# A change to a kernel

A Trainium2 kernel in Tile. Each change is traced through the code before it is run; then its result is given, and at the end why.

## The inputs

From the reference program:

~~~python
D_MODEL = 1024
BATCH = 1
SEQ = 2048
DEPTH = 1
DEC_BATCH = 8
DEC_SEQ = 16
PAST_LEN = 1024
CHUNK = 64
A_HEADS = 8
A_HEAD_DIM = 64
A_WIDTH = A_HEADS * A_HEAD_DIM
A_BAND_CHUNKS = 8
A_WINDOW = A_BAND_CHUNKS * CHUNK
A_BAND = A_WINDOW + CHUNK
MAX_REL = 256
B_HEADS = 4
B_HEAD_DIM = 64
B_WIDTH = B_HEADS * B_HEAD_DIM
CONV_W = 4
C_WIDTH = D_MODEL - A_WIDTH - B_WIDTH
C_GROUP = 16
C_GROUPS = C_WIDTH // C_GROUP
C_STATE = 64
D_FF = 4 * D_MODEL
IN_SIZES = (A_WIDTH, A_WIDTH, A_WIDTH, 3 * B_WIDTH, B_HEADS, B_HEADS, B_WIDTH, C_WIDTH)
IN_WIDTH = 3 * A_WIDTH + 4 * B_WIDTH + 2 * B_HEADS + C_WIDTH
DN_ALPHA = (2.0 * DEPTH) ** 0.25
DN_BETA = (8.0 * DEPTH) ** -0.25
LN_EPS = 1e-5
RMS_EPS = 1e-6
NEG_INF = -1e30
kernel_name = 'hymba_streaming_encoder_step'
_first_inputs = setup_inputs
_narrow_inputs = setup_inputs
~~~

The reference program's inputs, by name, type and shape:

~~~text
x_prompt: float32 [1, 2048, 1024]
x_sample: float32 [8, 16, 1024]
cache_a_k: float32 [1, 8, 512, 8, 64]
cache_a_v: float32 [1, 8, 512, 8, 64]
state_b_conv: float32 [1, 8, 3, 768]
state_b_ssm: float32 [1, 8, 4, 64, 64]
state_c_re: float32 [1, 8, 16, 64]
state_c_im: float32 [1, 8, 16, 64]
w_in: float32 [1, 1024, 2824]
a_rel_bias: float32 [1, 8, 513]
b_conv_w: float32 [1, 4, 768]
b_conv_b: float32 [1, 768]
b_a_log: float32 [1, 4]
b_dt_bias: float32 [1, 4]
b_norm_w: float32 [1, 64]
c_a_re: float32 [1, 16, 64]
c_a_im: float32 [1, 16, 64]
c_log_dt: float32 [1, 16]
c_b_re: float32 [1, 16, 64, 16]
c_b_im: float32 [1, 16, 64, 16]
c_c_re: float32 [1, 16, 16, 64]
c_c_im: float32 [1, 16, 16, 64]
c_d: float32 [1, 16, 16]
c_glu_w: float32 [1, 256, 256]
c_glu_b: float32 [1, 256]
w_out: float32 [1, 1024, 1024]
ln1_g: float32 [1, 1024]
ln1_b: float32 [1, 1024]
w_up: float32 [1, 1024, 4096]
b_up: float32 [1, 4096]
w_down: float32 [1, 4096, 1024]
ln2_g: float32 [1, 1024]
ln2_b: float32 [1, 1024]
~~~

## The kernel

This version passes the check below. Parts that the changes do not touch are left out, as marked.

~~~python
import math
from contextlib import ExitStack
import numpy as np
import concourse.bass as bass
import concourse.tile as tile
from concourse import mybir
F32 = mybir.dt.float32
F32R = mybir.dt.float32r
BF16 = mybir.dt.bfloat16
I32 = mybir.dt.int32
AF = mybir.ActivationFunctionType
OP = mybir.AluOpType
AX = mybir.AxisListType
PSUM = bass.MemoryType.PSUM
DM = 1024
# ... lines 16 to 19 left out
PARTS = ((0, 768, ((0, 384), (384, 384))),
# ... lines 21 to 24 left out
HPITCH = 8 * (16 * 128 + 16)
NDIAG = 4
# ... lines 27 to 31 left out
class K:
    def __init__(self, nc, tc, A):
        self.nc, self.tc, self.A = nc, tc, A
        self.es = ExitStack()
    def pool(self, name, bufs, space=None, es=None, side=None):
        kw = {"space": space} if space is not None else {}
        if side:
            kw["side"] = side
        if space != bass.MemoryType.DRAM:
            kw["reuse_waits"] = "tile"
        return (es or self.es).enter_context(self.tc.tile_pool(name=name, bufs=bufs, **kw))
    def split(self, hi, lo, src):
        nc = self.nc
        nc.scalar.copy(hi, src)
        nc.vector.tensor_tensor(lo, src, hi.bitcast(F32), OP.subtract)
    def mm3(self, out, lh, ll, rh, rl, first, last):
        mm = self.nc.tensor.matmul
        mm(out, lh, rh, start=first, stop=False)
        mm(out, lh, rl, start=False, stop=False)
        mm(out, ll, rh, start=False, stop=last)
    def ld(self, pool, name):
        t = pool.tile(list(self.A[name].shape), F32, name="ld_" + name)
        self.nc.sync.dma_start(t, self.A[name])
        return t
    def run(self, upto=99):
        nc, A = self.nc, self.A
        with self.es:
            self.cst = self.pool("cst", 1)
            self.dram = self.pool("dram", 1, bass.MemoryType.DRAM)
            d = self.dram
            def parts(name, rows):
                return [d.tile([rows, T], F32, name=f"{name}{j}") for j, (_, T, _) in enumerate(PARTS)]
            self.bT = parts("bT", 768)
            TA = (512, 512, 512, 640)
            self.qT, self.kT = ([d.tile([512, T], F32, name=f"{n}{j}") for j, T in enumerate(TA)]
                                for n in ("qT", "kT"))
            self.gT = parts("gT", 256)
            self.vS = [d.tile([T, 512], F32, name=f"vS{j}") for j, T in enumerate(TA)]
            self.baS = [d.tile([T, 8], F32, name=f"baS{j}") for j, (_, T, _) in enumerate(PARTS)]
            self.aD = d.tile([NDIAG, 4 * HPITCH], F32, name="aD")
            self.gD = d.tile([NTILE, 4, 128], F32, name="gD")
            self.tD = d.tile([2, NDIAG, 4 * HPITCH], F32, name="tD")
# ... lines 74 to 78 left out
            self.x1 = d.tile([NT, DM], F32, name="x1")
            self.ident = self.ld(self.cst, "c_ident")
# ... lines 81 to 96 left out
    def merge(self, *streams):
        now = [[0.0, i, g, p] for i, (g, p) in enumerate(streams)]
        while now:
            s = min(now)
            try:
                s[0] += next(s[2]) * s[3]
            except StopIteration:
                now.remove(s)
    def mix(self, upto):
        nc, A = self.nc, self.A
        bes, ses = ExitStack(), ExitStack()
        self.bp = self.pool("bp", 3, PSUM, es=bes, side="right")
        self.brp = self.pool("brp", 1, PSUM, es=bes, side="right")
        self.pp = self.pool("pp", 2, PSUM, es=ses)
        self.s5p = self.pool("s5p", 2, PSUM, es=ses)
# ... lines 112 to 120 stand in the diff
            self.b_pools(bes)
            for i in range(12):
                next(dense)
                if i % 6 == 5:
                    self.parts_done += 1
                for _ in range(PACE1):
# ... lines 127 to 133 stand in the diff
        nc.sync.dma_start(A["o_v"], self.vS[3])
        ses.close()
        bes.close()
    def deltanet(self):
        gates = -1
        def ready(t):
            return self.parts_done > min(t // 6, 2)
        for t in [0, 2, 4, 6, 8, 10, 16, 12, 14]:
# ... lines 142 to 147 left out
            blk = self.bw.tile([32 * n, 16, 16], F32, name="blk", tag="blk", bufs=2)
# ... lines 149 to 153 left out
            for x, (T, U) in zip(st, TU()):
                self.b_solve(x, T, U)
                o = self.bw.tile([128, 1, 4, 64], F32, name="o", tag="o", bufs=2)
# ... lines 157 to 163 left out
    def evac(self, dst, src, scale=None):
        self.nc.scalar.activation(dst, src, AF.Copy, scale=scale or 1.0)
# ... lines 166 to 181 left out
    def load_x(self, t0, groups):
        x = {}
        for z, (n0, n) in enumerate(groups):
# ... lines 185 to 192 left out
    def feat(self, idx, x, groups, out, by_group=False, w=None):
# ... lines 194 to 197 left out
        for m, z in todo:
            n = groups[z][1]
            ms = slice(m * 128, (m + 1) * 128)
# ... lines 201 to 204 left out
    def to_rows(self, dst, r0, c0, groups, scale=None):
        def out(m, z, ps):
# ... lines 207 to 209 left out
            self.nc.sync.dma_start(dst[r0 + m * 128:r0 + (m + 1) * 128, c0 + n0:c0 + n0 + n], st)
        return out
    def tok(self, src, nw, x, groups, out):
        w = self.weights(src, nw)
        for t in range(sum(n for _, n in groups) // 128):
            z, o = divmod(t, groups[0][1] // 128)
            ts = slice(o * 128, o * 128 + 128)
# ... lines 217 to 223 left out
    def project1(self, es):
# ... lines 225 to 228 left out
        for j, (t0, T, groups) in enumerate(PARTS):
            w = self.weights(A["w_inA"][0])
            x = self.load_x(t0, groups)
            def keep_u(m, z, ps):
# ... lines 233 to 235 left out
                nc.scalar.copy(up[m][:, 0:8, c0:c0 + n // 16], v[:, 7::-1])
# ... lines 237 to 269 left out
    def at(self, parts, t, rows=None):
        j, i = divmod(t, 6)
        return parts[j], slice(i * 128, i * 128 + 128)
    def at_a(self, parts, t):
        j = min(t // 4, 3)
        return parts[j], slice((t - 4 * j) * 128, (t - 4 * j) * 128 + 128)
    def rsqrt(self, pool, x, n, tag):
        V = self.nc.vector
# ... lines 278 to 286 left out
        for _ in range(3):
            V.tensor_tensor(s, cur, cur, OP.mult)
            V.tensor_tensor(s, s, xh, OP.mult)
            V.scalar_tensor_tensor(z, s, 1.5, cur, OP.add, OP.mult)
            cur = z
# ... lines 292 to 297 stand in the diff
        nc, A = self.nc, self.A
        V = nc.vector
        c = self.bc = self.pool("bc", 1, es=es, side="right")
# ... lines 301 to 307 stand in the diff
        self.ones = c.tile([128, 128], F32, name="ones")
        V.memset(self.ones, 1.0)
# ... lines 310 to 315 stand in the diff
            nc.gpsimd.memset(zb, 0.0)
            for t in range(NDIAG):
                for u in range(2):
                    nc.sync.dma_start(self.heads_ap(self.tD[u, t]), zb.rearrange("p (h i) -> p h i", h=4))
        def t4(name, *more):
# ... lines 321 to 327 left out
    def b_pools(self, es):
        self.bw = self.pool("bw", 1, es=es, side="right")
        self.bk = self.pool("bk", 3, es=es, side="right")
    def b_gates(self, j):
        nc = self.nc
        V, mm = nc.vector, nc.tensor.matmul
        t0, T, _ = PARTS[j]
        t0, n = t0 // 128, T // 128
        bw = self.bw
        sl = slice(t0, t0 + n)
        sh = [128, n, 4]
        ba = bw.tile([128, n, 8], F32, name="ba", tag="ba")
# ... lines 340 to 344 left out
        x, y, w = (bw.tile(sh, F32, name="bg" + q, tag="bg" + q) for q in "xyw")
        V.tensor_tensor(x, ba[:, :, 4:8], self.dtb.unsqueeze(1).to_broadcast(sh), OP.add)
# ... lines 347 to 351 left out
        V.tensor_scalar(w, w, 1.0, 1e-30, OP.subtract, OP.add)
# ... lines 353 to 356 left out
        V.tensor_tensor(g, g, self.nea.unsqueeze(1).to_broadcast(sh), OP.mult)
        ps = self.bp.tile([128, 512], F32, name="bps", tag="b", bufs=2)
# ... lines 359 to 363 left out
        mm(ps[:, 0:m], self.tri, gf[:, 0:m], start=True, stop=True)
        mm(ps[:, 128:128 + m], self.blk, gf[:, 0:m], start=True, stop=True)
        if j == 2:
            mm(ps[:, m:m + 4], self.tri16, gf[:, m:m + 4], start=True, stop=True)
            mm(ps[:, 128 + m:132 + m], self.blk16, gf[:, m:m + 4], start=True, stop=True)
        V.tensor_copy(fl(self.gc), ps[:, 0:4 * n])
        nc.scalar.activation(fl(self.egc), ps[:, 0:4 * n], AF.Exp)
        V.tensor_tensor(fl(self.kd), ps[:, 128:128 + 4 * n], fl(self.gc), OP.subtract)
# ... lines 372 to 374 left out
        gt = bw.tile([4 * n, 128], F32, name="gct", tag="gct")
        nc.scalar.activation(gt, pt[0:4 * n, 0:128], AF.Copy, scale=-1.0)
        nc.sync.dma_start(self.gD[sl].rearrange("t h i -> (t h) i"), gt)
        gs = bw.tile([128, m, 2], F32, name="gs", tag="gs")
        V.tensor_tensor(gs, gf[:, 0:m].unsqueeze(2).to_broadcast([128, m, 2]),
                        self.sel.unsqueeze(1).to_broadcast([128, m, 2]), OP.mult)
        ps = self.bp.tile([128, 512], F32, name="bps", tag="b", bufs=2)
        mm(ps[:, 0:2 * m], self.ones, gs.rearrange("p m c -> p (m c)"), start=True, stop=True)
        nc.scalar.activation(self.egt[:, t0:t0 + np_].rearrange("p t h c -> p (t h c)"), ps[:, 0:2 * m], AF.Exp)
        if j == 2:
            g16 = bw.tile([128, 4, 8], F32, name="g16", tag="g16")
            V.tensor_tensor(g16, self.g[:, 16].unsqueeze(2).to_broadcast([128, 4, 8]),
                            self.sel16.unsqueeze(1).to_broadcast([128, 4, 8]), OP.mult)
# ... lines 388 to 394 stand in the diff
        n = 1
        sam = t0 == 16
        bw, bk, bp = self.bw, self.bk, self.bp
        T = n * 128
# ... lines 399 to 401 left out
        s2 = bw.tile([128, 6, T], F32, name="s2", tag="s2")
        cv = bw.tile([128, 6, 8 if sam else 1, 3], F32, name="cv", tag="cv")
        for f in range(6):
            fr = slice(f * 128, (f + 1) * 128)
            if sam:
                cin = bw.tile([128, 8, 19], F32, name="cins", tag="cin", bufs=3)
# ... lines 408 to 412 left out
            else:
                cin = bw.tile([128, T + 3], F32, name="cin", tag="cin", bufs=3)
# ... lines 415 to 429 left out
            th = bw.tile([128, T], F32, name="th", tag="th", bufs=2)
            nc.scalar.activation(th, s2[:, f], AF.Tanh, scale=0.5)
            V.scalar_tensor_tensor(s2[:, f], th, 1.0, s2[:, f], OP.add, OP.mult)
        if sam:
# ... lines 434 to 436 left out
        qk = bw.tile([128, n, 8, 64], F32, name="qk", tag="qk", bufs=2)
        ss = bw.tile([128, n * 8], F32, name="ss", tag="ss", bufs=2)
        R = []
        for i in range(n):
            t = t0 + i
            ts = slice(i * 128, (i + 1) * 128)
# ... lines 443 to 445 left out
            nc.scalar.copy(qk[:, i], ps.rearrange("p (h d) -> p h d", h=8))
            sq = self.t2("sq").rearrange("p a (b d) -> p (a b) d", d=64)
# ... lines 448 to 452 left out
            r = bk.tile([128, 4, 128], F32, name="R", tag="R")
            V.tensor_tensor(r[:, :, 0:64], ps[:, 0:256].rearrange("p (h d) -> p h d", h=4),
                            self.hbeta[:, t].unsqueeze(2).to_broadcast([128, 4, 64]), OP.mult)
            R.append(r)
        V.tensor_scalar(ss, ss, 4e-6, None, OP.add)
        rn = self.rsqrt(bw, ss, n * 8, "bn").rearrange("p (t h) -> p t h", h=8)
        F = bw.tile([128, n, 6, 4], F32, name="F", tag="F", bufs=2)
        tt = slice(t0, t0 + n)
# ... lines 461 to 466 left out
        st = []
        for i in range(n):
            t = t0 + i
            def fb(j, m):
# ... lines 471 to 484 stand in the diff
            nc.gpsimd.tensor_tensor(as8(qdkb), qk[:, i], fb(2, 8), OP.mult)
            nc.gpsimd.tensor_tensor(R[i][:, :, 64:128], qk[:, i, 4:8], fb(4, 4), OP.mult)
            kd = bk.tile([128, 4, 64], F32, name="kdec", tag="kdec")
            V.tensor_tensor(kd, qk[:, i, 4:8], fb(5, 4), OP.mult)
            qknT = self.t2("qknT")
            qdT = bk.tile([128, 2, 128], F32, name="qdT", tag="qdT")
            kbT = bw.tile([128, 2, 128], F32, name="kbT", tag="kbT", bufs=2)
# ... lines 492 to 494 left out
            nc.scalar.copy(qknT, ps.rearrange("p (f t) -> p f t", f=4))
            ps = bp.tile([128, 512], F32, name="bps", tag="b", bufs=2)
            for f in range(4):
                nc.tensor.transpose(ps[:, f * 128:(f + 1) * 128], qdkb[:, f], self.ident)
# ... lines 499 to 519 stand in the diff
        nc = self.nc
        V = nc.vector
        bw = self.bw
        P = len(st) * 32
        Ti = bw.tile([P, 2, 16, 16], F32, name="Ti", tag="Ti", bufs=1)
        tp = bw.tile([P, 256], F32, name="tp", tag="tp")
        V.tensor_copy(Ti[:, 0], self.id16[:P])
        for j in range(15):
# ... lines 528 to 530 left out
            V.tensor_tensor(pr, blk[:, j, j + 1:16].unsqueeze(2).to_broadcast(sh),
                            Ti[:, 0, j:j + 1, 0:j + 1].to_broadcast(sh), OP.mult)
            V.tensor_tensor(Ti[:, 0, j + 1:16, 0:j + 1], Ti[:, 0, j + 1:16, 0:j + 1], pr, OP.subtract)
        V.tensor_copy(Ti[:, 1], Ti[:, 0].rearrange("p i j -> p j i"))
        def load():
            for i, s in enumerate(st):
                k = s["t"] % NDIAG
                TU = bw.tile([128, 2, 4, 128], F32, name="TU", tag="TU", bufs=3)
                for u in range(2):
                    nc.sync.dma_start(self.diag_ap(self.tD[u, k]), Ti[i * 32:(i + 1) * 32, u])
                    nc.sync.dma_start(TU[:, u], self.heads_ap(self.tD[u, k]))
                yield TU[:, 0], TU[:, 1]
        return load
    def b_solve(self, s, T, U):
        nc = self.nc
# ... lines 546 to 563 stand in the diff
        ws = bw.tile([128, 4, 64], F32, name="wsb", tag="wsb", bufs=2)
        V.tensor_copy(ws, px[:, :, 64:128])
        ps = bp.tile([128, 512], F32, name="bqs", tag="q", bufs=1)
        for p in range(2):
            nc.tensor.transpose(ps[:, p * 128:(p + 1) * 128],
                                ws[:, 2 * p:2 * p + 2].rearrange("p a d -> p (a d)"), self.ident)
        nc.scalar.copy(wT, ps[:, 0:256].rearrange("p (a t) -> p a t", a=2))
        s["X"], s["wT"] = R, wT
    def b_rec(self, st, o):
        nc = self.nc
        V, mm = nc.vector, nc.tensor.matmul
        S = self.S
        for i, s in enumerate(st):
            t, X, wT, qdT, qkT, kd = (s[k] for k in ("t", "X", "wT", "qdT", "qkT", "kd"))
            vn = self.bw.tile([128, 4, 64], F32, name="vn", tag="vn", bufs=2)
            for c in range(2):
                r = slice(c * 64, c * 64 + 64)
                ps = self.brp.tile([128, 512], F32, name="brs", tag="r")
                for p in range(2):
                    mm(ps[r, p * 128:(p + 1) * 128], wT[:, p, r], S[:, p], start=True, stop=True)
                V.tensor_tensor(vn[r], X[r, :, 0:64], ps[r, 0:256].rearrange("p (h e) -> p h e", h=4), OP.subtract)
                ps = self.brp.tile([128, 512], F32, name="brs", tag="r")
# ... lines 586 to 592 stand in the diff
                       vn[r, 2 * p:2 * p + 2].rearrange("p a d -> p (a d)"), start=True, stop=True)
                for h in range(4):
                    q = slice((h % 2) * 64, (h % 2) * 64 + 64)
                    V.scalar_tensor_tensor(S[q, h // 2, q], S[q, h // 2, q], self.egt[q, t, h, c:c + 1],
                                           ps[q, 256 + (h // 2) * 128 + q.start:256 + (h // 2) * 128 + q.stop],
                                           OP.mult, OP.add)
                nc.scalar.copy(o[r, i], ps[r, 0:256].rearrange("p (h e) -> p h e", h=4))
    def b_rec_sample(self, s, o):
        nc, A = self.nc, self.A
        V, mm = nc.vector, nc.tensor.matmul
        p_ = self.bw
        X, wT, qdT, qkT, kd = (s[k] for k in ("X", "wT", "qdT", "qkT", "kd"))
        def t4k(name):
            return p_.tile([128, 2, 4, 128], F32, name=name, tag="TU", bufs=3).rearrange("p a b c -> p (a b) c")
# ... lines 607 to 612 stand in the diff
                nc.gpsimd.memset(Sb, 0.0)
                nc.gpsimd.memset(xm, 0.0)
                for q in range(2):
                    r = slice(q * 64, q * 64 + 64)
                    V.tensor_copy(Sb[r, :, r], Sc[r, p])
                for b in range(8):
                    nc.gpsimd.tensor_copy(xm[:, b, b * 16:b * 16 + 16], src[:, p, b * 16:b * 16 + 16])
                for b in range(8):
# ... lines 621 to 627 stand in the diff
        V.tensor_tensor(vn, X[:, :, 0:64], ps[:, 0:256].rearrange("p (h e) -> p h e", h=4), OP.subtract)
        ps = self.brp.tile([128, 512], F32, name="brs", tag="r")
        through(ps, qdT, False)
        nc.scalar.copy(o[:, 0], ps[:, 0:256].rearrange("p (h e) -> p h e", h=4))
        for p in range(2):
            ps = self.brp.tile([128, 512], F32, name="brs", tag="r")
            for q in range(2):
                h = 2 * p + q
                r = slice(q * 64, q * 64 + 64)
                vm = self.t2("vm").rearrange("p a b -> p (a b)").rearrange("p (b e) -> p b e", b=8)
                V.tensor_tensor(vm, vn[:, h:h + 1].to_broadcast([128, 8, 64]),
                                self.sel16.unsqueeze(2).to_broadcast([128, 8, 64]), OP.mult)
                mm(ps[r], kd[:, h], vm.rearrange("p b e -> p (b e)"), start=True, stop=True)
                V.tensor_tensor(Sc[r, p], Sc[r, p], self.egt16[r, h].unsqueeze(2).to_broadcast([64, 8, 64]), OP.mult)
                V.tensor_tensor(Sc[r, p], Sc[r, p], ps[r].rearrange("p (b e) -> p b e", b=8), OP.add)
        nc.sync.dma_start(A["o_ss"], Sc)
    def b_out(self, t0, n, o):
        nc = self.nc
        V = nc.vector
        bw, bp = self.bw, self.bp
        T = n * 128
        of = o.rearrange("p t h e -> p (t h) e")
        sq = bw.tile([128, n * 4, 64], F32, name="osq", tag="po", bufs=4)
        nc.gpsimd.tensor_tensor(sq, of, of, OP.mult)
        ms = bw.tile([128, n * 4], F32, name="ms", tag="ms", bufs=2)
        V.tensor_reduce(ms, sq, AX.X, OP.add)
        V.tensor_scalar(ms, ms, 1.0 / 64, 1e-6, OP.mult, OP.add)
        rn = self.rsqrt(bw, ms, n * 4, "on")
        V.tensor_tensor(sq, of, rn.unsqueeze(2).to_broadcast([128, n * 4, 64]), OP.mult)
        g = bw.tile([128, 2, T], F32, name="gt", tag="po", bufs=4)
        gsrc, gs = self.at(self.gT, t0)
        gs = slice(gs.start, gs.start + T)
        nc.sync.dma_start(g, gsrc[:, gs].rearrange("(f p) t -> p f t", p=128))
        th = bw.tile([128, 2, T], F32, name="gth", tag="po", bufs=4)
        nc.scalar.activation(th, g, AF.Tanh, scale=0.5)
        V.scalar_tensor_tensor(g, th, 1.0, g, OP.add, OP.mult)
        ps = self.brp.tile([128, 512], F32, name="brs", tag="r")
# ... lines 665 to 670 left out
    def s5_setup(self):
        nc = self.nc
        V = nc.vector
        c = self.s5c
        tes = ExitStack()
        tp = self.pool("s5t", 1, es=tes, side="right")
        are, aim, ldt = self.ld(tp, "s5_are"), self.ld(tp, "s5_aim"), self.ld(tp, "s5_ldt")
        x1b, x2b = self.ld(tp, "s5_x1b"), self.ld(tp, "s5_x2b")
        self.x1c, self.x2c = self.ld(c, "s5_x1c"), self.ld(c, "s5_x2c")
        self.dI, self.h0 = self.ld(c, "s5_dI"), self.ld(c, "s5_h0")
        sg = self.ld(c, "c_sgn")
# ... lines 682 to 691 left out
        V.tensor_scalar(kk, kk, BIG, None, OP.subtract)
        c1 = 6.28125
        c2 = math.floor((2 * math.pi - c1) * 2 ** 21) / 2 ** 21
        c3 = float(np.float32(2 * math.pi - c1 - c2))
# ... lines 696 to 703 left out
        cs, sn = t16("cs"), t16("sn")
        V.tensor_tensor(cs, s, s, OP.mult)
        V.tensor_scalar(cs, cs, -2.0, 1.0, OP.mult, OP.add)
# ... lines 707 to 711 left out
        V.tensor_tensor(pr[:, 1], mag, cs, OP.mult)
# ... lines 713 to 719 left out
        V.tensor_scalar(l1, lr, 1.0, None, OP.subtract)
# ... lines 721 to 726 left out
        V.tensor_tensor(n1, n1, n2, OP.subtract)
# ... lines 728 to 733 left out
        crb = cr.unsqueeze(2).to_broadcast(S3)
        cib = cis.unsqueeze(2).to_broadcast(S3)
# ... lines 736 to 740 left out
        V.tensor_tensor(self.st2, self.st2, t1, OP.subtract)
        m1, m2 = tp.tile([128, 8, 16], F32, name="s5m1"), tp.tile([128, 8, 16], F32, name="s5m2")
        def cmul(dr, di, ar, ai, br, bi, n):
            if n > 1:
                br, bi = br.to_broadcast([128, n, 16]), bi.to_broadcast([128, n, 16])
            V.tensor_tensor(m1[:, :n], ar, br, OP.mult)
            V.tensor_tensor(m2[:, :n], ai, bi, OP.mult)
            V.tensor_tensor(dr, m1[:, :n], m2[:, :n], OP.subtract)
# ... lines 749 to 764 left out
        t2 = tp.tile([128, 16, 64], F32, name="s5tw")
        q1, q2 = t16("q1"), t16("q2")
        for l in range(11):
            n = 1 << max(l - 4, 0)
            V.tensor_tensor(q1, cs, cs, OP.mult)
            V.tensor_tensor(q2, sn, sn, OP.mult)
            if l >= 4:
                V.tensor_tensor(q1, q1, q2, OP.add)
                V.tensor_scalar(q1, q1, -0.5, 1.5, OP.mult, OP.add)
                V.tensor_tensor(cs, cs, q1, OP.mult)
                V.tensor_tensor(sn, sn, q1, OP.mult)
                o, t = slice(n, 2 * n), t2[:, :, 0:n]
                cb, sb = (x.unsqueeze(2).to_broadcast([128, 16, n]) for x in (cs, sn))
                V.tensor_tensor(Tc[:, :, o], Tc[:, :, 0:n], cb, OP.mult)
                V.tensor_tensor(t, Ts[:, :, 0:n], sb, OP.mult)
                V.tensor_tensor(Tc[:, :, o], Tc[:, :, o], t, OP.subtract)
# ... lines 781 to 783 left out
                V.tensor_tensor(q1, cs, cs, OP.mult)
                V.tensor_tensor(q2, sn, sn, OP.mult)
            V.scalar_tensor_tensor(sn, sn, 2.0, cs, OP.mult, OP.mult)
            V.tensor_tensor(cs, q1, q2, OP.subtract)
# ... lines 788 to 792 left out
        hs, h1 = self.ld(tp, "s5_h0s"), tp.tile([128, 16, 8], F32, name="s5h1")
        hf = self.hfin[:, :, 1:9]
        V.tensor_tensor(hf, self.h0, pr[:, 16].unsqueeze(2).to_broadcast([128, 16, 8]), OP.mult)
        V.tensor_tensor(h1, hs, self.pis[:, 16].unsqueeze(2).to_broadcast([128, 16, 8]), OP.mult)
        V.tensor_tensor(hf, hf, h1, OP.add)
        tes.close()
    def s5_psum(self):
        return self.s5p.tile([128, 512], F32, name="s5p", tag="sp")
    def s5(self):
        nc, A = self.nc, self.A
# ... lines 803 to 809 stand in the diff
        zt = s5m.tile([128, 2, 112], F32, name="zt")
        nc.gpsimd.memset(zt, 0.0)
        nc.sync.dma_start(self.kS.rearrange("(a g) h z -> (g h) a z", a=2)[:, :, 0:112], zt)
        for gb in range(16 // G):
            gs = slice(gb * G, gb * G + G)
# ... lines 815 to 820 left out
            for o in range(G):
                g = slice(gb * G + o, gb * G + o + 1)
                sh, sw = [128, 17, 16], [128, 16, 16]
                V.tensor_tensor(ZC[:, o], self.x1c[:, g].to_broadcast(sh), self.prs[:, :, g].to_broadcast(sh), OP.mult)
                nc.gpsimd.tensor_tensor(tz[:, o], self.x2c[:, g].to_broadcast(sh), self.pi[:, :, g].to_broadcast(sh),
                                        OP.mult)
                V.tensor_tensor(WB[:, o], self.st1[:, g].to_broadcast(sw), self.pr[:, 0:16, g].to_broadcast(sw),
                                OP.mult)
                nc.gpsimd.tensor_tensor(tw[:, o], self.st2[:, g].to_broadcast(sw),
                                        self.pis[:, 0:16, g].to_broadcast(sw), OP.mult)
            V.tensor_tensor(ZC, ZC, tz, OP.subtract)
# ... lines 832 to 838 left out
            nc.scalar.copy(WBt, ps.rearrange("p (g a b) -> p g a b", g=G, a=2))
            Kt = s5d.tile([16, G, 16, 16], F32, name="Kt", tag="Kt", bufs=1)
            ps = psum()
            for o in range(G):
                mm(ps[:16, o * 256:(o + 1) * 256], self.st1[:, gb * G + o],
                   ZC[:, o, 0:16].rearrange("p j h -> p (j h)"), start=True, stop=True)
            nc.scalar.copy(Kt, ps[:16].rearrange("p (a j h) -> p a j h", a=G, j=16))
# ... lines 846 to 848 left out
            for o in range(G):
                k = self.kS[gb * G + o]
                nc.sync.dma_start(Tm[:, o], bass.AP(tensor=k.tensor, offset=k.offset,
                                                    ap=[[16, 8], [KPITCH, 16], [1, 256]]))
            ps = psum()
            for o in range(G):
                for hf in range(2):
                    mm(ps[:, o * NC5:(o + 1) * NC5], WBt[:, o, hf], U[:, o, hf], start=hf == 0, stop=hf == 1)
            pv = ps[:, :G * NC5].rearrange("p (a c) -> p a c", a=G)
            V.tensor_tensor(self.hfin[:, gs, 1:9], self.hfin[:, gs, 1:9], pv[:, :, 128:136], OP.add)
            X, Z, B = (s5d.tile([128, G, 128], F32, name=n, tag=n, bufs=1) for n in ("sX", "sZ", "sB"))
# ... lines 860 to 865 left out
            lo, up = slice(0, 64), slice(64, 128)
            V.tensor_tensor(X, pv[:, :, 0:128], Tc, OP.mult)
            V.tensor_tensor(B[lo], pv[up, :, 0:128], Ts[up], OP.mult)
            V.tensor_tensor(B[up], pv[lo, :, 0:128], Ts[lo], OP.mult)
            V.tensor_tensor(X, X, B, OP.subtract)
            for o in range(G):
                g = gb * G + o
                V.tensor_tensor_scan(Z[:, o], self.rho[:, g:g + 1].to_broadcast([128, 128]), X[:, o], 0.0,
# ... lines 874 to 881 left out
            for hf in range(2):
                ps = psum()
                for o in range(G):
                    out = ps[:, o * NC5:(o + 1) * NC5]
                    mm(out, Tm[:, o, hf * 128:(hf + 1) * 128], U[:, o, 0], start=True, stop=False)
                    if hf:
                        mm(out, Tm[:, o, 0:128], U[:, o, 1], start=False, stop=False)
                    mm(out, ZC[:, o, 1 + hf * 8:9 + hf * 8].rearrange("p j h -> p (j h)"), HP[:, o],
# ... lines 890 to 900 left out
        glb = self.ld(zp, "glu_b")
# ... lines 902 to 904 left out
        for b in range(8):
            ts = slice(b * 2, b * 2 + 2)
# ... lines 907 to 919 left out
            for m in range(2):
                ps = psum()
                for k in range(2):
                    mm(ps[:, :2 * NC5], glw[:, k, m * 128:(m + 1) * 128], z[k].rearrange("p t c -> p (t c)"),
# ... lines 924 to 933 left out
    def attention(self, es):
# ... lines 935 to 939 left out
        self.sw = self.pool("sw", 1, es=es)
# ... lines 941 to 945 left out
        for h in range(8):
            rv = c.tile([128, 640], F32, name="rv", tag="rv")
            nc.sync.dma_start(rv, bass.AP(tensor=r.tensor, offset=r.offset + h * 767, ap=[[1, 128], [1, 640]]))
# ... lines 949 to 971 left out
    def a_kblock(self, b):
        nc = self.nc
        ks = self.ak.tile([128, 8, 512], F32R, name="kst", tag="kst")
        for i in range(4):
            kr = self.ak.tile([128, 4, 128], F32, name="kr", tag="kr", bufs=1)
            nc.sync.dma_start(kr, self.tsplit(self.kT, b * 4 + i))
            ts = slice(i * 128, (i + 1) * 128)
            for q in range(2):
                r, o = slice(q * 64, q * 64 + 64), slice(64 - q * 64, 128 - q * 64)
                hi = ks[r, q::2, ts]
                nc.scalar.copy(hi, kr[r])
                nc.vector.tensor_tensor(ks[o, q::2, ts], kr[r], hi.bitcast(F32), OP.subtract)
        self.kst[b] = ks
    def a_tile(self, i):
        nc = self.nc
        V = nc.vector
# ... lines 988 to 999 left out
        for q in range(2):
            rr, o = slice(q * 64, q * 64 + 64), slice(64 - q * 64, 128 - q * 64)
# ... lines 1002 to 1006 left out
    def a_scores(self, t, p):
        nc = self.nc
        V, mm = nc.vector, nc.tensor.matmul
# ... lines 1010 to 1041 left out
    def a_values(self, t, p, P):
        nc = self.nc
        V, mm = nc.vector, nc.tensor.matmul
# ... lines 1045 to 1085 left out
    def a_sample(self, b):
        nc, A = self.nc, self.A
        V, mm = nc.vector, nc.tensor.matmul
# ... lines 1089 to 1091 left out
        K = w.tile([128, 4, 528], F32, name="sK", tag="sK")
        nc.sync.dma_start(K[:, :, 0:512], A["ckT"][b])
        nc.sync.dma_start(K[:, :, 512:528], self.kT[3][:, o0:o0 + 16].rearrange("(f p) t -> p f t", p=128))
        vt = w.tile([128, 4, 512], F32, name="sV", tag="sV")
        nc.sync.dma_start(vt, A["cv"][b].rearrange("(j p) n -> p j n", p=128))
        vn = w.tile([16, 512], F32, name="sVn", tag="sVn")
# ... lines 1098 to 1116 left out
        ps = self.atp.tile([128, 512], F32, name="tps", tag="t")
        for j in range(4):
            nc.tensor.transpose(ps[:, j * 128:(j + 1) * 128], P[:, j * 128:(j + 1) * 128], self.ident)
        nc.scalar.copy(PT[:, 0:4], ps.rearrange("p (k t) -> p k t", t=128))
        ps = self.atp.tile([128, 512], F32, name="tps", tag="t")
# ... lines 1122 to 1124 left out
        for h in range(8):
            out = ob[(h % 2) * 64:(h % 2) * 64 + 64, h // 2, 0:16]
            hs, qs = slice(h * 64, h * 64 + 64), slice(h * 16, h * 16 + 16)
            for j in range(4):
                mm(out, vt[:, j, hs], PT[:, j, qs], start=j == 0, stop=False)
            mm(out, vn[:, hs], PT[0:16, 4, qs], start=False, stop=True)
        V.tensor_copy(self.sos[:, :, bs], ob[:, :, 0:16])
    def layer_norm(self, pool, y, g, b, tag):
        nc = self.nc
        V = nc.vector
# ... lines 1135 to 1142 left out
        V.scalar_tensor_tensor(y, y, mv[:, 0:1], g, OP.subtract, OP.mult)
        V.scalar_tensor_tensor(y, y, rn, b, OP.mult, OP.add)
    def bc_rows(self, pool, name):
        t = pool.tile([128, DM], F32, name="row_" + name)
        a = self.A[name]
        self.nc.sync.dma_start(t, bass.AP(tensor=a.tensor, offset=a.offset, ap=[[0, 128], [1, DM]]))
        return t
    def w_load(self, es):
        nc, A = self.nc, self.A
        wp = self.pool("wo", 1, es=es)
        self.woh, self.wol = (wp.tile([128, 8, DM], F32R, name="wo" + q) for q in "hl")
        self.wp = wp
    def w_part(self, k):
        nc = self.nc
        for n in range(2):
            ns = slice(n * 512, (n + 1) * 512)
# ... lines 1159 to 1161 left out
    def w_out(self, es):
        nc, A = self.nc, self.A
        V = nc.vector
# ... lines 1165 to 1173 left out
        for t in range(NTILE):
            ts = slice(t * 128, (t + 1) * 128)
# ... lines 1176 to 1180 left out
            x = rp.tile([128, DM], F32, name="xres", tag="xres", bufs=1)
            nc.sync.dma_start(x, A["x"][ts])
            ps = pp.tile([128, DM], F32, name="wops", tag="wops")
            for n in range(2):
                ns = slice(n * 512, (n + 1) * 512)
                for k in range(8):
                    self.mm3(ps[:, ns], mh[:, k], ml[:, k], wh[:, k, ns], wl[:, k, ns], k == 0, k == 7)
            y = rp.tile([128, DM], F32, name="y1", tag="y1")
            for n in range(2):
                ns = slice(n * 512, (n + 1) * 512)
# ... lines 1191 to 1207 left out
    def ffn(self, es):
        nc, A = self.nc, self.A
        V = nc.vector
# ... lines 1211 to 1218 left out
        bu = self.ld(cp, "b_up")
# ... lines 1220 to 1225 left out
        def load(t0, nt):
            n = nt * 64
            x4 = [[self.fxq[z].tile([128, 8, n], F32R, name=f"fx{q}{z}", tag=f"fx{q}{z}") for q in "hl"] for z in range(2)]
            for i in range(nt):
                x = self.fxq[0].tile([128, DM], F32, name="fx", tag="fx")
                nc.sync.dma_start(x, self.x1[(t0 + i) * 128:(t0 + i + 1) * 128])
                for hb in range(2):
# ... lines 1233 to 1236 left out
                    pv = ps.rearrange("p (k t) -> p k t", k=4)
                    a = i * 128
                    while a < (i + 1) * 128:
                        z = a // n
                        e = min((i + 1) * 128, (z + 1) * n)
                        hb4 = slice(hb * 4, hb * 4 + 4)
                        self.split(x4[z][0][:, hb4, a - z * n:e - z * n], x4[z][1][:, hb4, a - z * n:e - z * n],
                                   pv[:, :, a - i * 128:e - i * 128])
# ... lines 1245 to 1247 left out
        for bi, (t0, nt) in enumerate(blocks):
            T = nt * 128
# ... lines 1250 to 1252 left out
            for i in range(nt):
                y = cp.tile([128, DM], F32, name=f"fy{i}", tag=f"fy{i}")
                nc.sync.dma_start(y, self.x1[(t0 + i) * 128:(t0 + i + 1) * 128])
                ys.append(y)
            for c in range(8):
                wu, wd = [], []
                for down, dst in enumerate((wu, wd)):
                    for k in range(4):
                        dst.append(self.wpre.pop(0) if self.wpre else self.f_weights(rp, "fwr", down, c, k))
                hs = []
                hs = [[hp.tile([128, T], F32R, name=f"h{q}{m}", tag=f"h{q}{m}") for q in "hl"] for m in range(4)]
                for z in range(2):
                    for m in range(4):
                        hh, hl = hs[m]
                        zs = slice(z * n, (z + 1) * n)
                        ps = up.tile([128, 512], F32, name="fup", tag="fu")
                        for k in range(8):
                            ws = slice((k % 2) * 512 + m * 128, (k % 2) * 512 + m * 128 + 128)
# ... lines 1271 to 1276 left out
                        V.tensor_tensor(hl[:, zs], r, hh[:, zs].bitcast(F32), OP.subtract)
                if c == 7 and bi + 1 < len(blocks):
                    xs = load(*blocks[bi + 1])
                for i in range(nt):
                    ts = slice(i * 128, (i + 1) * 128)
                    for z in range(2):
                        zs = slice(z * 512, (z + 1) * 512)
# ... lines 1284 to 1294 left out
def host_consts():
    i = np.arange(128)
    c = {}
    c["c_ident"] = np.eye(128, dtype=np.float32)
    sg = np.ones((128, 2), np.float32)
# ... lines 1300 to 1302 left out
    J, I = i[:, None], i[None, :]
    def same(n):
        return J // n == I // n
    for n, tag in ((64, ""), (16, "16")):
        tri = (same(n) & (J <= I)).astype(np.float32)
# ... lines 1308 to 1314 stand in the diff
    a = {k: np.asarray(v) for k, v in inp.items()}
    d = host_consts()
    x = np.concatenate([a["x_prompt"].reshape(SEQ, DM), a["x_sample"].reshape(128, DM)], 0)
    d["x"] = x
    d["xT"] = np.ascontiguousarray(x.T)
# ... lines 1320 to 1323 left out
    d["w_inA"] = np.stack([chunk(c0, 256) for c0 in cols])
    d["w_inG"] = np.concatenate([chunk(1024, 256), chunk(2304, 8)], 2)
    def st(p, q):
        return np.ascontiguousarray(np.concatenate([p, q], 0))
    are, aim = a["c_a_re"][0].T, a["c_a_im"][0].T
    d["s5_are"], d["s5_aim"] = st(are, are), st(aim, aim)
    d["s5_ldt"] = np.ascontiguousarray(np.broadcast_to(a["c_log_dt"][0][None], (128, 16)))
# ... lines 1331 to 1334 left out
    dI = np.zeros((16, 16, 16), np.float32)
    ii = np.arange(16)
# ... lines 1337 to 1342 left out
    d["b_nw"] = np.concatenate([a["b_norm_w"][0]] * 2)[:, None]
    d["b_alog"] = np.broadcast_to(a["b_a_log"][0], (128, 4))
    d["b_dtb"] = np.broadcast_to(a["b_dt_bias"][0], (128, 4))
    d["b_hist"] = a["state_b_conv"][0].transpose(2, 0, 1).reshape(6, 128, 8, 3).transpose(1, 0, 2, 3)
    d["b_s0"] = a["state_b_ssm"][0].reshape(8, 2, 2, 64, 64).transpose(2, 3, 1, 0, 4)
    d["relrev"] = a["a_rel_bias"][0][:, np.minimum(129 + np.arange(767), 512)]
# ... lines 1349 to 1358 left out
    d["glu_b"] = np.ascontiguousarray(a["c_glu_b"][0].reshape(2, 128).T)
    return {k: np.ascontiguousarray(v) for k, v in d.items()}
OUTS = {"o_hc": (128, 16, 9), "o_cvs": (128, 6, 8, 3), "o_cvp": (128, 6, 3), "o_sp": (128, 2, 128),
        "o_ss": (128, 2, 8, 64), "o_k": (512, 640), "o_v": (640, 512), "o_y": (NT, DM)}
def kernel(**inputs):
# ... lines 1364 to 1380 left out
    C = np.ascontiguousarray
    return (C(y[:SEQ]).reshape(1, SEQ, DM), C(y[SEQ:]).reshape(8, 16, DM),
            C(k[:, :512].T).reshape(1, 1, 512, 8, 64), C(v[:512]).reshape(1, 1, 512, 8, 64),
            C(cvp.transpose(2, 1, 0)).reshape(1, 1, 3, 768), np.stack(S).reshape(1, 1, 4, 64, 64),
# ... lines 1385 to 1390 left out
~~~

## The check

Each version is built for the chip and then run in the instruction-level simulator with its race detector on. The run must end, and the outputs must be finite and agree with the reference within bounds. A version can fail by a data race, a semaphore race, a deadlock, NaN or inf, wrong values, a read of memory that it has not written, or a refusal by the build. The simulator fills memory that was never written with NaN and refuses most reads of bytes that still belong to an earlier tile. Tile gives a tile its slot at its first write; tiles of one tag take their slots in the order in which the code first writes them, while other ready work may be reordered; a deadlock over slots is found when the kernel is built.

## Change 1, to the kernel above

~~~diff
--- before.py
+++ after.py
@@ -112,9 +112,12 @@
         self.flip = 0
         self.parts_done = 0
         deltanet = self.deltanet()
+        self.s5c = self.pool("s5c", 1, es=ses)
         with ExitStack() as es:
             dense = self.project1(es)
-            for _ in range(6):
+            next(dense)
+            self.s5_setup()
+            for _ in range(5):
                 next(dense)
             self.parts_done = 1
             self.b_consts(bes)
@@ -127,7 +130,6 @@
                     next(deltanet)
             for _ in dense:
                 pass
-        self.s5c = self.pool("s5c", 1, es=ses)
         with ExitStack() as es:
             self.merge((self.project2(es), 1.0), (deltanet, PACE_B), (self.s5(), PACE_C))
         nc.sync.dma_start(A["o_k"], self.kT[3])
@@ -292,6 +294,8 @@
         return z
     def heads_ap(self, a):
         return bass.AP(tensor=a.tensor, offset=a.offset, ap=[[128, 128], [HPITCH, 4], [1, 128]])
+    def chunk_ap(self, a, c):
+        return bass.AP(tensor=a.tensor, offset=a.offset + c * (64 * 128 + 64), ap=[[128, 64], [HPITCH, 4], [1, 64]])
     def diag_ap(self, a):
         return bass.AP(tensor=a.tensor, offset=a.offset, ap=[[16 * 128 + 16, 32], [128, 16], [1, 16]])
     def b_consts(self, es):
@@ -301,7 +305,8 @@
         self.tri, self.tri16 = self.ld(c, "c_tri"), self.ld(c, "c_tri16")
         self.blk, self.blk16 = self.ld(c, "c_blk"), self.ld(c, "c_blk16")
         self.sel, self.sel16 = self.ld(c, "c_sel"), self.ld(c, "c_sel16")
-        self.moff, self.id16 = self.ld(c, "c_moff"), self.ld(c, "c_id16")
+        self.mtri, self.mtri16, self.moff = self.ld(c, "c_mtri"), self.ld(c, "c_mtri16"), self.ld(c, "c_moff")
+        self.id16 = self.ld(c, "c_id16")
         self.cw, self.cb, self.nw = self.ld(c, "b_cw"), self.ld(c, "b_cb"), self.ld(c, "b_nw")
         self.nea, self.dtb = self.ld(c, "b_alog"), self.ld(c, "b_dtb")
         self.hist = self.ld(c, "b_hist")
@@ -310,6 +315,9 @@
         V.tensor_scalar(self.nw, self.nw, 0.5, None, OP.mult)
         nc.scalar.activation(self.nea, self.nea, AF.Exp)
         V.tensor_scalar(self.nea, self.nea, -1.0, None, OP.mult)
+        self.CT = [c.tile([128, 4, 128], F32, name=f"CT{i}") for i in range(2)]
+        for x in self.CT:
+            nc.gpsimd.memset(x, 0.0)
         with ExitStack() as tes:
             tp = self.pool("bct", 1, es=tes, side="right")
             zb = tp.tile([128, 512], F32, name="zb")
@@ -388,7 +396,7 @@
             mm(ps[:, 256:288], self.ones, g16.rearrange("p h c -> p (h c)"), start=True, stop=True)
             nc.scalar.activation(self.egt16.rearrange("p h c -> p (h c)"), ps[:, 256:288], AF.Exp)
     def t2(self, name, tag="pa"):
-        return self.bw.tile([128, 4, 128], F32, name=name, tag=tag, bufs=7 if tag == "pa" else 3)
+        return self.bw.tile([128, 4, 128], F32, name=name, tag=tag, bufs=5 if tag == "pa" else 1)
     def b_pre(self, t0, blk, bi):
         nc, A = self.nc, self.A
         V, mm = nc.vector, nc.tensor.matmul
@@ -471,14 +479,16 @@
                 return F[:, i, j:j + m // 4].rearrange("p a h -> p (a h)").unsqueeze(2).to_broadcast([128, m, 64])
             def as8(x):
                 return x.rearrange("p a (b d) -> p (a b) d", d=64)
-            DT, DM_ = self.t2("DT"), self.t2("DM")
+            DT, DM_ = (bw.tile([128, 4, 64], F32, name=x, tag=x, bufs=2) for x in ("DT", "DM"))
             gd = self.gD[t]
-            nc.sync.dma_start(DT, bass.AP(tensor=gd.tensor, offset=gd.offset, ap=[[0, 128], [128, 4], [1, 128]]))
+            for c in range(2):
+                nc.sync.dma_start(DT[c * 64:c * 64 + 64], bass.AP(tensor=gd.tensor, offset=gd.offset + c * 64,
+                                                                  ap=[[0, 64], [128, 4], [1, 64]]))
             for h in range(4):
                 nc.scalar.activation(DT[:, h], DT[:, h], AF.Relu, bias=self.gc[:, t, h:h + 1])
             nc.scalar.activation(DT, DT, AF.Exp, scale=-1.0)
-            tri = self.tri16 if sam else self.tri
-            nc.gpsimd.tensor_tensor(DM_, DT, tri.unsqueeze(1).to_broadcast([128, 4, 128]), OP.mult)
+            tri = self.mtri16 if sam else self.mtri
+            nc.gpsimd.tensor_tensor(DM_, DT, tri.unsqueeze(1).to_broadcast([128, 4, 64]), OP.mult)
             qkn = self.t2("qkn")
             V.tensor_tensor(as8(qkn), qk[:, i], fb(0, 8), OP.mult)
             qdkb = self.t2("qdkb")
@@ -499,21 +509,24 @@
             pv = ps.rearrange("p (f t) -> p f t", f=4)
             nc.scalar.copy(qdT, pv[:, 0:2])
             nc.scalar.copy(kbT, pv[:, 2:4])
-            at = bw.tile([128, 4, 128], F32, name="at", tag="at", bufs=2)
-            qkT = bk.tile([128, 4, 128], F32, name="qkT", tag="qkT")
+            at = bw.tile([128, 4, 64], F32, name="at", tag="at", bufs=2)
+            qkT = bk.tile([128, 4, 64], F32, name="qkT", tag="qkT")
             for q in range(2):
                 r = slice(q * 64, q * 64 + 64)
                 ps = bp.tile([128, 512], F32, name="bps", tag="b", bufs=2)
-                pv = ps.rearrange("p (k h i) -> p k h i", k=2, h=2)
-                for k, (rh, dst) in enumerate(((kbT, at), (qknT, qkT))):
+                pv = ps[:, 0:256].rearrange("p (k h i) -> p k h i", k=2, h=2)
+                for k, rh in enumerate((kbT, qknT)):
                     for p in range(2):
-                        mm(pv[:, k, p], qknT[r, 2 + p], rh[r, p], start=True, stop=True)
+                        for c in range(2):
+                            cs = slice(c * 64, c * 64 + 64)
+                            mm(pv[cs, k, p], qknT[r, 2 + p, cs], rh[r, p, cs], start=True, stop=True)
                 for k, (dst, dec) in enumerate(((at, DT), (qkT, DM_))):
                     V.tensor_tensor(dst[:, q::2], pv[:, k], dec[:, q::2], OP.mult)
-            nc.sync.dma_start(self.heads_ap(self.aD[t % NDIAG]), at)
+            for c in range(2):
+                nc.sync.dma_start(self.chunk_ap(self.aD[t % NDIAG], c), at[c * 64:c * 64 + 64])
             nc.sync.dma_start(blk[bi * 32:bi * 32 + 32], self.diag_ap(self.aD[t % NDIAG]))
             if not sam:
-                nc.gpsimd.tensor_tensor(at, at, self.moff.unsqueeze(1).to_broadcast([128, 4, 128]), OP.mult)
+                nc.gpsimd.tensor_tensor(at, at, self.moff.unsqueeze(1).to_broadcast([128, 4, 64]), OP.mult)
             st.append(dict(t=t, R=R[i], kd=kd, qdT=qdT, qkT=qkT, ao=None if sam else at))
         return st[0]
     def b_inverse(self, st, blk):
@@ -546,18 +559,21 @@
         V, mm = nc.vector, nc.tensor.matmul
         bw, bk, bp = self.bw, self.bk, self.bp
         R, ao = s["R"], s["ao"]
-        def heads(lhs, rhs):
+        def heads(lhs, rhs, n=128):
             ps = bp.tile([128, 512], F32, name="bqs", tag="q", bufs=1)
             for h in range(4):
-                mm(ps[:, h * 128:(h + 1) * 128], lhs[:, h], rhs[:, h], start=True, stop=True)
-            return ps.rearrange("p (h i) -> p h i", h=4)
+                mm(ps[:, h * n:(h + 1) * n], lhs[:, h], rhs[:, h], start=True, stop=True)
+            return ps[:, 0:4 * n].rearrange("p (h i) -> p h i", h=4)
         R3 = R
         if ao is not None:
-            CT = self.t2("CT", "so")
-            nc.scalar.copy(CT, heads(T, ao))
-            for _ in range(3):
-                x, R3 = R3, self.t2("R3", "so")
-                V.tensor_tensor(R3, R, heads(CT, x), OP.subtract)
+            CT = self.CT[s["t"] % 2]
+            px = heads(T, ao, 64)
+            for c in range(2):
+                r = slice(c * 64, c * 64 + 64)
+                nc.scalar.copy(CT[r, :, r], px[r])
+            R3 = self.t2("R3", "so")
+            for i in range(3):
+                V.tensor_tensor(R3, R, heads(CT, R3 if i else R), OP.subtract)
         px = heads(U, R3)
         nc.scalar.copy(R, px)
         wT = bk.tile([128, 2, 128], F32, name="wT", tag="wT")
@@ -586,7 +602,7 @@
                 for p in range(2):
                     mm(ps[r, p * 128:(p + 1) * 128], qdT[:, p, r], S[:, p], start=True, stop=False)
                     for h in (2 * p, 2 * p + 1):
-                        mm(ps[r, h * 64:(h + 1) * 64], qkT[r, h, r], vn[r, h], start=False, stop=h % 2 == 1)
+                        mm(ps[r, h * 64:(h + 1) * 64], qkT[r, h], vn[r, h], start=False, stop=h % 2 == 1)
                 for p in range(2):
                     mm(ps[:, 256 + p * 128:256 + (p + 1) * 128],
                        kd[r, 2 * p:2 * p + 2].rearrange("p a d -> p (a d)"),
@@ -607,6 +623,11 @@
         Sc = t4k("Sc").rearrange("p a c -> p (a c)").rearrange("p (a b e) -> p a b e", a=2, b=8)
         for q in range(2):
             nc.sync.dma_start(Sc[q * 64:(q + 1) * 64], A["b_s0"][q])
+        qkf = t4k("qkf")[:, 0:4]
+        nc.gpsimd.memset(qkf, 0.0)
+        for c in range(2):
+            r = slice(c * 64, c * 64 + 64)
+            V.tensor_copy(qkf[r, :, r], qkT[r])
         def through(ps, src, last):
             for p in range(2):
                 Sb, xm = t4k("Sb"), t4k("xm")
@@ -621,7 +642,7 @@
                     mm(ps[:, p * 128:(p + 1) * 128], xm[:, b], Sb[:, b], start=b == 0, stop=last and b == 7)
                 if not last:
                     for h in (2 * p, 2 * p + 1):
-                        mm(ps[:, h * 64:(h + 1) * 64], qkT[:, h], vn[:, h], start=False, stop=h % 2 == 1)
+                        mm(ps[:, h * 64:(h + 1) * 64], qkf[:, h], vn[:, h], start=False, stop=h % 2 == 1)
         ps = self.brp.tile([128, 512], F32, name="brs", tag="r")
         through(ps, wT, True)
         vn = p_.tile([128, 4, 64], F32, name="vns", tag="vn", bufs=2)
@@ -803,7 +824,6 @@
         V, mm = nc.vector, nc.tensor.matmul
         psum = self.s5_psum
         G = 2
-        self.s5_setup()
         mes = ExitStack()
         s5m = self.pool("s5m", 1, es=mes, side="right")
         s5d = self.pool("s5d", 2, es=mes, side="right")
@@ -1308,7 +1328,10 @@
         c["c_tri" + tag] = tri
         c["c_blk" + tag] = same(n).astype(np.float32)
         c["c_sel" + tag] = (i[:, None] // n == np.arange(128 // n)[None]).astype(np.float32)
-    c["c_moff"] = (same(64) & (J // 16 < I // 16)).astype(np.float32)
+    J, I = i[:, None] % 64, i[None, :64]
+    c["c_mtri"] = (J <= I).astype(np.float32)
+    c["c_mtri16"] = (same(16) & (J <= I)).astype(np.float32)
+    c["c_moff"] = (J // 16 < I // 16).astype(np.float32)
     c["c_id16"] = np.broadcast_to(np.eye(16, dtype=np.float32), (128, 16, 16)).copy()
     return c
 def layout(inp):
~~~

### Trace

**1. The hunks in order.**
- `mix`: pool `s5c` (left side, `ses`) opens before `project1`. `s5_setup()` runs after the first `next(dense)`.
- `chunk_ap`: new DRAM pattern into `aD`.
- `b_consts`: loads `c_mtri` and `c_mtri16`; `c_moff` becomes 64 wide; two persistent `CT` tiles are zeroed.
- `t2`: tag `pa` goes from 7 to 5 bufs, `so` from 3 to 1.
- `b_pre`: `DT`, `DM`, `at` and `qkT` become `[128, 4, 64]`; score matmuls go per chunk; `at` is stored by two DMAs.
- `b_solve`: `CT` is built from 64-column products; `R3` is updated in place.
- `b_rec`: `qkT[r, h]` replaces `qkT[r, h, r]`.
- `b_rec_sample`: new `qkf` from `t4k`, tag `TU`.
- `s5`: its call of `s5_setup` is removed.
- `host_consts`: new masks.

**2. The moved `s5_setup`.** Does it read anything not yet made? It uses `self.s5c`, opened just before, its own pool `s5t`, and loads from `A`. `tes.close()` comes before `b_consts` opens `bc` on the same side, so the right-hand stack nests. Much of the body is left out, and the combined space of `s5c`, `s5t` and the `project1` pools cannot be formed from the printed lines.

**3. Masks.** `same` reads `J` and `I` from the enclosing function, so after the rebinding it yields `[128, 64]`. For row 70, J = 6: `c_mtri` keeps i >= 6 within the chunk, and `c_mtri16` keeps 6 to 15. These are the old block-diagonal masks in compact form. `c_moff` follows the same pattern.

**4. `DT`.** For c = 1, partitions 64 to 127 read `gd.offset + 64` with `[[0, 64], [128, 4], [1, 64]]`, which is -gc of tokens 64 to 127 for four heads. The Relu bias `self.gc[:, t, h:h + 1]` is per partition and covers both chunks. Where j > i, Relu gives 0 and Exp gives 1, so everything stays finite.

**5. Score matmuls.** At q = 0, `r` is 0:64. Operand `qknT[r, 2 + p, cs]` is 64 by 64 and the output `pv[cs, k, p]` sits on partitions `cs`. Could two row tiles meet in one bank, the case for which the Trainium skill's PSUM page reports a collision? One `ps` is allocated per q, so every write into it comes from row tile q; only the column tile differs, and column tiles hold different partitions. Each matmul is a complete group with `start=True`; a later start clears bits but not data. The columns reach 256, inside one bank. VectorE then reads `[128, 2, 64]` against `dec[:, q::2]`, so the shapes agree.

**6. The `aD` round trip.** `chunk_ap` for c = 1 starts at 64*128 + 64 = 8256. Block 4 of `diag_ap` starts at 4*2064 = 8256. Each head has 8 blocks of 2064, 16512 in all, which is `HPITCH`. Block 7 starts at 14448, row 112 and column 112, inside chunk 1. Every byte `diag_ap` reads has been written by one of the two stores, and Tile orders accesses to the DRAM tile.

**7. `b_solve`.** `heads(T, ao, 64)`: T is block diagonal in blocks of 16, so output row m sums only rows of its own chunk. `px[r]` is `[64, 4, 64]` and goes to `CT[r, :, r]` on the same partitions; the off-diagonal quarters keep the memset zero. Does `R3` in place with one `so` buffer corrupt the iteration? The argument `heads(CT, R3)` is issued before the write to `R3`, and Tile orders that write after the matmuls that read it. Trip 0 uses `R`, trips 1 and 2 use `R3`: the same three steps as before. Only `R3` now takes `so` in the printed lines.

**8. `b_rec`.** `qkT[r, h]` is 64 by 64 on partitions `r`, the same values as the former diagonal slice. The accumulation order is unchanged.

**9. `b_rec_sample`.** The slots of tag `TU` need counting. The helper is `p_.tile([128, 2, 4, 128], F32, name=name, tag="TU", bufs=3)`, so each call takes one of three slots; the slice `[:, 0:4]` on `qkf` does not make it smaller or change its tag. First writes, in code order:
- `Sc` by the two DMAs from `b_s0`: slot 1. Its last access is `nc.sync.dma_start(A["o_ss"], Sc)`, at the end of the function.
- `qkf` by `nc.gpsimd.memset(qkf, 0.0)`: slot 2. Its last access is `mm(..., qkf[:, h], vn[:, h], ...)` in the branch `if not last`, which runs only in `through(ps, qdT, False)`.
- `Sb` in the first trip of `through(ps, wT, True)`, by memset: slot 3.
- `xm` in the same trip: a fourth slot is needed.

**10. Can any of the three be freed before `xm` is written?** Earlier holders, the `TU` tiles of `load()`, can release since their solves do not depend on this code, so all three slots are available at best. `Sb` is released after `mm(..., xm[:, b], Sb[:, b], ...)`, which needs `xm`. `qkf` is released in the second `through`, whose `vn` comes from the first `through`'s PSUM, which again needs `xm`. `Sc` is released after both. Could `qkf` take its slot late? Tiles of one tag are first written in code order, and `qkf` stands before `Sb` and `xm`. So the cycle holds on every schedule. Previously the live set was `Sc`, `Sb`, `xm`: exactly three.

**11. Remaining check.** `qkf` would be correct in value: zeros plus `qkf[r, :, r]` from `qkT[r]`, `[64, 4, 64]` on matching partitions. Its lifetime is the fault.

**12. Weighing.** The compact layout, masks, addresses and in-place solve agree with the earlier arithmetic. Left-out space totals leave some chance of a refusal. The certain fault is four live tiles on tag `TU` with `bufs=3`, where `xm` waits for a slot that only work behind `xm` can free. A slot deadlock found at the build is expected.

Verdict before the run: it deadlocks (chance of passing: 4 in 100).

### Result

The version deadlocked.

~~~text
DeadlockException: Deadlock detected!
Tile DT_8705 (needed by I-8707, InstDMACopy from kernel.py::485) is waiting for a slot of tag 'DT' (without tag= or offset=, a tile's tag is its name) of pool 'bw' (bufs=2); all of that tag's slots are held by DT_7690, DT_8055.
Tile Ti_9206 (needed by I-9208, InstTensorCopy from kernel.py::539) is waiting for a slot of tag 'Ti' (without tag= or offset=, a tile's tag is its name) of pool 'bw' (bufs=1); all of that tag's slots are held by Ti_8192.
Tile xm_7359 (needed by I-7361, InstMemset from kernel.py::635) is waiting for a slot of tag 'TU' of pool 'bw' (bufs=3); all of that tag's slots are held by Sb_7358, Sc_7350, qkf_7353.
Tile cin_8637 (needed by I-8638, InstDMACopy from kernel.py::430) is waiting for a slot of tag 'cin' (without tag= or offset=, a tile's tag is its name) of pool 'bw' (bufs=3); all of that tag's slots are held by cin_8610, cin_8619, cin_8628.
Tile s2_8608 (needed by I-8612, InstActivation from kernel.py::435) is waiting for a slot of tag 's2' (without tag= or offset=, a tile's tag is its name) of pool 'bw' (bufs=1); all of that tag's slots are held by s2_7958.
Tile sK_12225 (needed by I-12226, InstDMACopy from kernel.py::1113) is waiting for a slot of tag 'sK' (without tag= or offset=, a tile's tag is its name) of pool 'sw' (bufs=1); all of that tag's slots are held by sK_12003.
Tile sV_12228 (needed by I-12229, InstDMACopy from kernel.py::1116) is waiting for a slot of tag 'sV' (without tag= or offset=, a tile's tag is its name) of pool 'sw' (bufs=1); all of that tag's slots are held by sV_12006.
Tile sVn_12230 (needed by I-12231, InstDMACopy from kernel.py::1118) is waiting for a slot of tag 'sVn' (without tag= or offset=, a tile's tag is its name) of pool 'sw' (bufs=1); all of that tag's slots are held by sVn_12008.
If the tiles on a line above must be live at the same time, raise bufs= for their tag or give some of them another tag.
  line 1396, in kernel: with tile.TileContext(nc) as tc:
~~~

## Why change 1 failed

Another version passed the same check. Against the failing version:

~~~diff
--- before.py
+++ after.py
@@ -623,7 +623,7 @@
         Sc = t4k("Sc").rearrange("p a c -> p (a c)").rearrange("p (a b e) -> p a b e", a=2, b=8)
         for q in range(2):
             nc.sync.dma_start(Sc[q * 64:(q + 1) * 64], A["b_s0"][q])
-        qkf = t4k("qkf")[:, 0:4]
+        qkf = self.t2("qkf")
         nc.gpsimd.memset(qkf, 0.0)
         for c in range(2):
             r = slice(c * 64, c * 64 + 64)
~~~

In `b_rec_sample` every call of `t4k` makes a tile with `tag="TU", bufs=3`; the slice `[:, 0:4]` on `qkf` changes neither its tag nor its slot. In code order the first writes are `Sc` (DMA from `A["b_s0"]`), `qkf` (memset), `Sb` (memset), then `xm`.

`Sc` lives until `nc.sync.dma_start(A["o_ss"], Sc)`. `qkf` is last read in `through(ps, qdT, False)`, whose `vn` depends on the first `through`. `Sb` is last read by the matmul that also reads `xm`. So all three holders wait for work behind `xm`, and `xm` waits for one of their slots. The message names the set: `xm_7359` waiting on tag `TU`, held by `Sb_7358`, `Sc_7350`, `qkf_7353`. The other lines (`DT`, `Ti`, `cin`, `s2`, `sK`, `sV`, `sVn`) are likely work stalled behind it.

The deciding rule, from the code and the check's statement: tiles of one tag share `bufs` slots and are first written in code order, so four live tiles cannot fit three slots.

The repair's `qkf = self.t2("qkf")` moves the tile to tag `pa` with five slots, leaving `Sc`, `Sb`, `xm` on `TU`. That is a cure: the live set fits again.

On a chip. The build stops while the instructions are being ordered, so no program exists and nothing reaches a chip.

The trace in hindsight. Steps 9 and 10 decided it: they counted `Sc`, `qkf`, `Sb` and `xm` against `bufs=3`, and the message names the same waiter and the same three holders. One remark in step 4 is too wide: for the sample tile `gc` is summed with `tri16` and restarts every 16 tokens, so where j > i in different blocks of 16 Relu need not give 0. Exp of a value at or below 0 still stays finite, so that step's conclusion holds. Recounted: 64*128 + 64 = 8256 = 4*2064, block 7 at 14448, pitch 16512, score columns up to 256, and `Sc`, `Sb`, `xm` as the earlier live set of three.

Step 2 left the space total open because of left-out lines; step 7's remark on tag `so` covers printed lines only. The passing version keeps the moved setup, the smaller `pa` and `so` counts and the compact masks, so its pass settles those doubts for this check.

To carry over. When a change adds a tile through a helper with a fixed tag and `bufs`, list every tile of that tag alive at once, in order of first write, and, where all `bufs` slots are held when the next one needs a slot, check that one of the holders can be released without work that waits for that next tile.
